# A change to a kernel

A Trainium2 kernel in Tile for eight cores. Each change is traced through the code before it is run; then its result is given, and at the end why.

## The inputs

From the reference program:

~~~python
D_MODEL = 1024
BATCH = 1
SEQ = 512
DEPTH = 2
N_A_LAYERS = DEPTH // 2
N_B_LAYERS = DEPTH - N_A_LAYERS
PLE_DIM = 256
SSM_DIM = D_MODEL
SSM_GROUP_DIM = 16
SSM_GROUPS = SSM_DIM // SSM_GROUP_DIM
SSM_STATE = 64
SSM_CHUNK = 128
N_HEADS = 8
HEAD_DIM = 64
Q_BLOCK = 128
REL_BUCKETS = 32
REL_MAX_EXACT = REL_BUCKETS // 2
REL_MAX_DIST = 128
D_FF = 2816
CONV_WIDTH = 3
NEG_INF = -1e30
EPS = 1e-6
kernel_name = "yoco_s5_diffattn_convffn_hybrid"
~~~

The reference program's inputs, by name, type and shape, before any split over the cores:

~~~text
x: bfloat16 [1, 512, 1024]
p: bfloat16 [2, 1, 512, 256]
ssm_norm: bfloat16 [1, 1024]
ssm_w_in: bfloat16 [1, 1024, 1024]
ssm_log_dt: bfloat16 [1, 64]
ssm_lambda_re: bfloat16 [1, 64, 64]
ssm_lambda_im: bfloat16 [1, 64, 64]
ssm_b_re: bfloat16 [1, 64, 64, 16]
ssm_b_im: bfloat16 [1, 64, 64, 16]
ssm_c_re: bfloat16 [1, 64, 16, 64]
ssm_c_im: bfloat16 [1, 64, 16, 64]
ssm_d: bfloat16 [1, 1024]
ssm_w_glu: bfloat16 [1, 1024, 2048]
kv_norm: bfloat16 [1024]
kv_w: bfloat16 [1024, 2048]
k_norm: bfloat16 [64]
attn_norm: bfloat16 [1, 1024]
attn_w_q: bfloat16 [1, 1024, 1024]
q_norm: bfloat16 [1, 64]
lambda_q1: bfloat16 [1, 64]
lambda_k1: bfloat16 [1, 64]
lambda_q2: bfloat16 [1, 64]
lambda_k2: bfloat16 [1, 64]
subln: bfloat16 [1, 128]
attn_w_o: bfloat16 [1, 1024, 1024]
rel_bias: bfloat16 [32, 8]
ffn_norm: bfloat16 [2, 1024]
ffn_w_up: bfloat16 [2, 1024, 5632]
ffn_conv_w: bfloat16 [2, 3, 5632]
ffn_conv_b: bfloat16 [2, 5632]
ffn_w_down: bfloat16 [2, 2816, 1024]
ple_norm: bfloat16 [2, 1024]
ple_w_gate: bfloat16 [2, 1024, 1024]
ple_w_proj: bfloat16 [2, 256, 1024]
~~~

## The kernel

This version passes the check below. Parts that the changes do not touch are left out, as marked.

~~~python
import math
import random
import ml_dtypes
import numpy as np
import concourse.bass as bass
from concourse import mybir
from concourse.masks import make_identity
AF = mybir.ActivationFunctionType
ALU = mybir.AluOpType
AX = mybir.AxisListType
BF = mybir.dt.bfloat16
F32 = mybir.dt.float32
I32 = mybir.dt.int32
def _groups(side):
    out, cur = [], None
    for tok in side.replace("(", " ( ").replace(")", " ) ").split():
        if tok == "(":
            cur = []
        elif tok == ")":
            out.append(cur)
            cur = None
        elif cur is None:
# ... lines 23 to 47 left out
    def __init__(self, pool, shape, dtype, kw, space, bufs):
        self.pool, self.shape, self.dtype, self.kw, self.space = pool, list(shape), dtype, kw, space
        self.key = (pool.key, kw.get("tag") or kw["name"])
        self.bufs = bufs
        self.real = None
        self.F = int(np.prod(shape[1:]))
        self.idx = np.arange(shape[0] * self.F, dtype=np.int32).reshape(shape)
        self.users = []
        self.writes = []
        self.reads = []
    def __getitem__(self, i):
        return Ap_(self, self.idx[i], (("i", i),))
class Ap_:
    def __init__(self, tile, idx, chain):
        self.tile, self.idx, self.chain = tile, idx, chain
    @property
    def shape(self):
        return list(self.idx.shape)
    def _n(self, idx, step):
        return Ap_(self.tile, idx, self.chain + (step,))
    def __getitem__(self, i):
        return self._n(self.idx[i], ("i", i))
    def rearrange(self, p, **kw):
        return self._n(_np_rearrange(self.idx, p, kw), ("r", p, kw))
    def unsqueeze(self, d):
        return self._n(np.expand_dims(self.idx, d), ("u", d))
    def to_broadcast(self, shp):
        return self._n(np.broadcast_to(self.idx, shp), ("b", shp))
    def bitcast(self, dt):
        return self._n(self.idx, ("c", dt))
    def region(self):
        a = self.idx
        lo, hi = int(a[(0,) * a.ndim]), int(a[(-1,) * a.ndim])
        F = self.tile.F
        return lo // F, hi // F, lo % F, hi % F
    def real(self):
        t = self.tile
        if t.real is None:
            t.real = t.pool.real.tile(t.shape, t.dtype, **t.kw)
# ... lines 87 to 101 left out
    def __init__(self, real, bufs, space="sb"):
        self.real, self.bufs, self.space = real, bufs, space
        Pool_.n += 1
        self.key = Pool_.n
    def tile(self, shape, dtype, name, tag=None, bufs=None):
        kw = {"name": name}
        if tag:
            kw["tag"] = tag
        if bufs:
            kw["bufs"] = bufs
        return Tile_(self, shape, dtype, kw, self.space, bufs or self.bufs)
# ... lines 113 to 116 left out
    def __init__(self):
        self.ops = []
        self.bias = 0.0
        self.hold = None
        self.stage = 0
    def add(self, eng, emit, reads, writes, dur, lat, table=None, nbytes=0, remote=False):
# ... lines 123 to 127 left out
        o.bias = self.bias
# ... lines 129 to 145 left out
            if a.tile.space == "ps":
# ... lines 147 to 196 left out
        left = {id(t): len(t.users) for o in ops for t in o.tiles}
# ... lines 198 to 304 left out
def _real(a):
    return a.real() if isinstance(a, Ap_) else a
class Eng_:
    def __init__(self, sched, real, name):
        self.sched, self.eng, self.name = sched, real, name
# ... lines 310 to 323 left out
            def emit():
                return getattr(self.eng, meth)(*[_real(a) for a in args], **{k: _real(v) for k, v in kw.items()})
            return self.sched.add(self.name, emit, r, w, dur, lat, table, nb)
        return rec
    def cost(self, meth, w, r, args, kw):
# ... lines 329 to 336 left out
        psum = any(x.tile.space == "ps" for x in r + w)
# ... lines 338 to 349 left out
        if self.name == "ACT":
            table = None
            f = kw.get("func", args[2] if len(args) > 2 and meth == "activation" else None)
            if f == AF.Gelu_apprx_tanh:
                table = (11,)
            elif f == AF.Tanh:
                table = (0, 11)
            elif f == AF.Exp:
                table = (0,)
            elif f == AF.Sin:
                table = (9,)
            return 55.0 + n / 1.2 + 93.0 * ptr + (93.0 if kw.get("accum_out") is not None else 0), 130.0, table, 0
        rate = {"memset": 0.85, "tensor_scalar": 4.0}.get(meth, 1.8)
        return 90.0 + rate * n, 130.0, None, 0
EPS = 1e-6
NCH = 2
T = 512 // NCH
OW = T // 8
NK = T // 8
NT = T // 128
LAM_INIT = 0.8 - 0.6 * math.exp(-0.3)
MAGIC = 12582912.0
CB = 8000.0
NITER = 300
MT = [(0, 128), (128, 128), (256, 96)]
NA = 9 + 8 + 65
def input_shard_spec():
    g = ("core_a", "core_b", "hbm")
    return {
        "ssm_w_in": (None, None, g),
        "ssm_log_dt": (None, g),
        "ssm_lambda_re": (None, g, None),
        "ssm_lambda_im": (None, g, None),
        "ssm_b_re": (None, g, None, None),
        "ssm_b_im": (None, g, None, None),
        "ssm_c_re": (None, g, None, None),
        "ssm_c_im": (None, g, None, None),
        "ssm_d": (None, g),
        "attn_w_q": (None, None, g),
        "rel_bias": (None, g),
        "ffn_w_down": (None, g, None),
    }
def _bucket_onehot():
    n = 511 - np.arange(640)
    nn = np.maximum(n, 0)
    nf = np.maximum(nn, 16).astype(np.float32)
    large = 16 + (np.log(nf / np.float32(16)) / np.float32(math.log(8.0)) * np.float32(16)).astype(np.int32)
    large = np.minimum(large, 31)
    b = np.where(nn < 16, nn, large)
    oh = np.zeros((33, 640), np.float32)
    for z in range(640):
        oh[b[z] if n[z] >= 0 else 32, z] = 1.0
    return oh
def kernel(tc, ins, outs):
    nc = tc.nc
    from contextlib import ExitStack
    with ExitStack() as st:
        _build(tc, nc, ins, outs[0], st)
def _build(tc, nc, ins, out, st):
    sch = Sched_()
    V, S, G = Eng_(sch, nc.vector, "DVE"), Eng_(sch, nc.scalar, "ACT"), Eng_(sch, nc.gpsimd, "POOL")
    SP, SQ = Eng_(sch, nc.sync, "SP"), Eng_(sch, nc.scalar, "ACT")
    pid = nc.sync.partition_id()
    src = ins.__getitem__
    ang_const = np.zeros((128, NA), np.float32)
    ang_const[:, 0:9] = np.arange(9)
    ang_const[:, 9:17] = 7 - np.arange(8)
    ang_const[:, 17:NA] = np.arange(-1, 64)
    ang_dram = nc.inline_tensor(ang_const, name="angc")
    oh_dram = nc.inline_tensor(_bucket_onehot().astype(ml_dtypes.bfloat16), name="ohc")
    aid = np.zeros((128, 128), np.float32)
    aid[np.arange(128), 127 - np.arange(128)] = 1.0
    aid_dram = nc.inline_tensor(aid.astype(ml_dtypes.bfloat16), name="aidc")
    bs_dram = nc.dram_tensor("bias_scratch", (1, 640), BF)
    gate_dram = nc.dram_tensor("gate_scratch", (64, 1), BF)
    def sbp(name, bufs):
        return Pool_(st.enter_context(tc.sbuf_pool(name=name, bufs=bufs)), bufs)
    cpool, wpool, rpool, work = sbp("const", 1), sbp("wts", 1), sbp("recv", 1), sbp("work", 2)
    psum = Pool_(st.enter_context(tc.psum_pool(name="ps", bufs=7)), 7, "ps")
    wpsum = Pool_(st.enter_context(tc.psum_pool(name="wps", bufs=1)), 1, "ps")
    def ps(shape, dt=F32):
        return psum.tile(shape, dt, name="ps", tag="ps")
    BUFS = {"k4": 3, "k2": 11, "k1": 10, "h": 12, "x": 6}
    def wt(cls, shape, dt, name):
        return work.tile(shape, dt, name=name, tag=cls, bufs=BUFS[cls])
    def mmg(lst):
        rd, wr, dur = [], [], 0.0
        for x in lst:
            wr.append(x[0])
            rd += [x[1], x[2]]
            n = int(np.prod(x[2].shape[1:])) if x[3] != "T" else x[1].shape[0]
            f32 = x[1].tile.dtype == F32
            dur += max(27.0, n / 1.95 + 1.0) * (4 if f32 else 1)
        wr = list({(id(a.tile), a.region()): a for a in wr}.values())
        rd = list({(id(a.tile), a.region()): a for a in rd}.values())
        def emit():
            r_ = None
            for x in lst:
                if x[3] == "T":
                    kw = {"tile_position": x[4]} if len(x) > 4 else {}
                    r_ = nc.tensor.transpose(x[0].real(), x[1].real(), x[2].real(), **kw)
                else:
                    r_ = nc.tensor.matmul(x[0].real(), x[1].real(), x[2].real(), start=x[3], stop=x[4])
            return r_
        return sch.add("PE", emit, rd, wr, dur, 230.0)
    def acc(o, pairs):
        return [(o, l, r, i == 0, i == len(pairs) - 1) for i, (l, r) in enumerate(pairs)]
    gates = []
    def wload(o, i):
        gate = None
        if len(gates) > 1 or not gates:
            w = gates[-2] if gates else h0[:, NCH - 1]
            w0 = w[(slice(0, 1),) + (slice(0, 1),) * (len(w.shape) - 1)]
            n = len(gates)
            def emit():
                nc.sync.dma_start(out=gate_dram[n:n + 1, :], in_=w0.real().rearrange("p " + dims(w0) + " -> p (" + dims(w0) + ")"))
            gate = sch.add("SP", emit, [w0], [], 380.0, 0.0)
        ld = SP.dma_start(out=o, in_=i)
        if gate is not None:
            ld.deps.add(gate.idx)
        gates.append(o)
    def dims(a):
        return " ".join("abcd"[:len(a.shape) - 1])
    h0 = wt("k1", [128, NCH, 8, OW], BF, "h0")
    sch.bias = 2e6
    x_sb = wt("k2", [64, 1024], BF, "x_sb")
    for c in range(NCH):
        SP.dma_start(out=x_sb[c * 32:(c + 1) * 32, :], in_=src("x")[0, bass.ds(pid * OW + c * T, OW), :])
    sch.bias = 1e6
    PA = cpool.tile([16, 128], BF, name="PA")
    SQ.dma_start(out=PA[0:4, :], in_=src("ssm_lambda_re")[0].rearrange("(gp gl) p -> gp (gl p)", gl=2))
    SQ.dma_start(out=PA[4:8, :], in_=src("ssm_lambda_im")[0].rearrange("(gp gl) p -> gp (gl p)", gl=2))
    SQ.dma_start(out=PA[8:16, :], in_=src("ssm_norm")[0].rearrange("(k p) -> k p", p=128))
    ldt = cpool.tile([128, 4], BF, name="ldt")
    for gl in range(2):
        SP.dma_start(
            out=ldt[gl * 64:(gl + 1) * 64, :],
            in_=src("ssm_log_dt")[0].rearrange("(gp gl) -> gl gp", gl=2)[gl:gl + 1, :].partition_broadcast(64),
        )
    angt = cpool.tile([128, NA], F32, name="angt")
    SP.dma_start(out=angt[:], in_=ang_dram[:, :])
    Bt = cpool.tile([128, 2, 4, 16], BF, name="Bt")
    SP.dma_start(out=Bt[:, 0], in_=src("ssm_b_re")[0].rearrange("(gp gl) p c -> (gl p) gp c", gl=2))
    SP.dma_start(out=Bt[:, 1], in_=src("ssm_b_im")[0].rearrange("(gp gl) p c -> (gl p) gp c", gl=2))
    Cn = cpool.tile([128, 2, 2, 64], BF, name="Cn")
    SP.dma_start(out=Cn[:, 0, 0, :], in_=src("ssm_c_re")[0].rearrange("g c p -> (g c) p"))
    SP.dma_start(out=Cn[:, 1, 0, :], in_=src("ssm_c_im")[0].rearrange("g c p -> (g c) p"))
    G.tensor_copy(Cn[:, :, 1, :], Cn[:, :, 0, :])
    Win = wpool.tile([128, 8, 128], BF, name="Win")
    SP.dma_start(out=Win[:], in_=src("ssm_w_in")[0].rearrange("(k p) m -> p k m", p=128))
    sch.bias = 0.0
    dskb = cpool.tile([128, 4], BF, name="dskb")
    for jm in range(4):
        SP.dma_start(out=dskb[jm * 32:(jm + 1) * 32, :], in_=src("ssm_d")[0].rearrange("(gp c) -> c gp", gp=4))
    PR = cpool.tile([49, 128], BF, name="PR")
# ... lines 505 to 509 left out
    CR = cpool.tile([8, 2, 352], BF, name="CR")
    SP.dma_start(out=CR[0:6], in_=src("ffn_conv_w").ap().rearrange("l j (h m) -> (l j) h m", h=2)[:, :, bass.ds(pid * 352, 352)])
    SP.dma_start(out=CR[6:8], in_=src("ffn_conv_b").ap().rearrange("l (h m) -> l h m", h=2)[:, :, bass.ds(pid * 352, 352)])
    p_sb = cpool.tile([64, 2, 256], BF, name="p_sb")
    for c in range(NCH):
        SP.dma_start(out=p_sb[c * 32:(c + 1) * 32],
                     in_=src("p")[:, 0, bass.ds(pid * OW + c * T, OW), :].rearrange("l t d -> t l d"))
    gqk = cpool.tile([128, 2, 64], BF, name="gqk")
    SP.dma_start(out=gqk[:, 0, :], in_=src("q_norm")[0:1, :].partition_broadcast(128))
    SP.dma_start(out=gqk[:, 1, :], in_=src("k_norm").ap().rearrange("(o d) -> o d", o=1).partition_broadcast(128))
    lqk = cpool.tile([128, 4, 64], BF, name="lqk")
    for i, nm in enumerate(["lambda_q1", "lambda_q2", "lambda_k1", "lambda_k2"]):
        SP.dma_start(out=lqk[:, i, :], in_=src(nm)[0:1, :].partition_broadcast(128))
    rbb = cpool.tile([32, 1], BF, name="rbb")
    SP.dma_start(out=rbb[:], in_=src("rel_bias")[:, :])
    oh = cpool.tile([33, 640], BF, name="oh")
    SP.dma_start(out=oh[:], in_=oh_dram[:, :])
    aidb = cpool.tile([128, 128], BF, name="aidb")
    SP.dma_start(out=aidb[:], in_=aid_dram[:, :])
    idb = cpool.tile([128, 128], BF, name="idb")
    sch.bias = 3e6
    sch.add("POOL", lambda: make_identity(nc, idb[:].real()), [], [idb[:]], 500.0, 130.0)
    sch.bias = 0.0
    ones = cpool.tile([128, 128], BF, name="ones")
    V.memset(ones[:], 1.0)
    Ipad = cpool.tile([128, 4, 7, 32], BF, name="Ipad")
    V.memset(Ipad[:], 0.0)
    for q in range(4):
        V.tensor_copy(Ipad[q * 32:(q + 1) * 32, q, 3, :], idb[q * 32:(q + 1) * 32, q * 32:(q + 1) * 32])
    def cols(P_, n, nm):
        pcp = ps([128, 64], BF)
        mmg([(pcp[:, 0:n], P_[:, :] if len(P_.shape) == 2 else P_[:].rearrange("p a b -> p (a b)"), idb[0:n, 0:n], "T")])
        pc_ = pc if nm is None else cpool.tile([128, n], F32, name=nm)
        V.tensor_copy(pc_[:], pcp[:, 0:n])
        return pc_
    pa_ = cols(PA, 16, "pca")
    lr, li, g_ssm = pa_[:, 0:4], pa_[:, 4:8], pa_[:, 8:16]
    pc = cpool.tile([128, 49], F32, name="pc")
    g_ffn, g_ple = [pc[:, 0:8], pc[:, 8:16]], [pc[:, 16:24], pc[:, 24:32]]
    g_kv, g_at, g_sub = pc[:, 32:40], pc[:, 40:48], pc[:, 48:49]
    def small(shape, dt, name):
        return work.tile(shape, dt, name=name, tag=f"{name}{shape[1]}", bufs=3)
    def newton(v, n, mul=None):
        y = small([128, n], F32, "nw_y")
        a = small([128, n], F32, "nw_a")
        V.tensor_scalar(y[:].bitcast(I32), v.bitcast(I32), -0.5, 1597463007.0, ALU.mult, ALU.add)
        V.tensor_tensor(a[:], y[:], y[:], ALU.mult)
        V.tensor_tensor(a[:], a[:], v, ALU.mult)
        V.scalar_tensor_tensor(a[:], a[:], -10.0 / 3, a[:], ALU.add, ALU.mult)
        if mul is not None:
            ym = small([128, n], F32, "nw_m")
            V.tensor_tensor(ym[:], y[:], mul, ALU.mult)
            y = ym
        V.scalar_tensor_tensor(y[:], a[:], 5.0, y[:], ALU.add, ALU.mult)
        return y
    def norm(x, g, n, o):
        sq = wt("h" if n == OW else "k1", [128, 8, n], BF, "sq")
        S.activation(sq[:], x, AF.Square)
        pss = ps([128, n])
        mmg(acc(pss[:], [(ones[:], sq[:, k, :]) for k in range(8)]))
        v = small([128, n], F32, "nv")
        V.tensor_scalar(v[:], pss[:], 1.0 / 1024, EPS, ALU.mult, ALU.add)
        xg = x
        if g is not None:
            xgt = wt("k1" if n == OW else "k2", [128, 8, n], F32, "xg")
            (G if n == OW else V).tensor_tensor(xgt[:], x, g.unsqueeze(2).to_broadcast([128, 8, n]), ALU.mult)
            xg = xgt[:]
        y = newton(v[:], n)
        for i, oi in enumerate(o if isinstance(o, list) else [o]):
            sl = slice(i * OW, (i + 1) * OW)
            V.scalar_tensor_tensor(oi, xg[:, :, sl], 0.375, y[:, sl].unsqueeze(1).to_broadcast([128, 8, OW]),
                                   ALU.mult, ALU.mult)
    def rt(nm, shape):
        t = rpool.tile(shape, BF, name=nm)
        t.real = rpool.real.tile(shape, BF, name=nm)
        return t
    H = [[rt(f"H{s}_{c}", [128, 8, 8, OW]) for c in range(NCH)] for s in range(3)]
    H.append(H[1])
    GR = [rt(f"GR{c}", [128, 8, OW]) for c in range(NCH)]
    OR = [rt(f"OR{c}", [128, 8, OW]) for c in range(NCH)]
    RR = [[rt(f"RR{l}_{c}", [128, 8, 8, OW]) for c in range(NCH)] for l in range(1)]
    RR.append(RR[0])
    FR = [H[0][c][:].rearrange("p s k t -> p s (k t)") for c in range(NCH)]
    uniq = [t for row in H[:3] for t in row] + GR + OR + RR[0]
    cc = st.enter_context(tc.collective(replica_groups=[list(range(8))], shared_outs=[t.real[:] for t in uniq],
                                        sems=9 * NCH))
    sem_i = [0]
    def xch(dst, mine, kind):
        s = cc.sems[sem_i[0]]
        sem_i[0] += 1
        f = " ".join("abc"[:len(dst.shape) - 2])
        def emit():
            if kind == "ag":
                kw = {"repeat": f"R p {f} -> S p R {f}"}
            else:
                kw = {"rearrange": f"R p S {f} -> S p R {f}"}
            r_ = inc = cc.remote_dma_broadcast_einops(dst.real(), mine.real(), remote_sem=s, **kw)
            cc.wait_inc(s, inc, acquire=[dst.real()])
            return None
        nb = int(np.prod(dst.shape)) * 2
        return sch.add("POOL", emit, [mine], [dst], 60.0, 0.0, None, nb, True)
    sch.bias = 1e6
    xt = ps([128, 8, 64], BF)
    mmg([(xt[:, k, :], x_sb[:, k * 128:(k + 1) * 128], idb[0:64, 0:64], "T") for k in range(8)])
    xs = [None] * NCH
    norm(xt[:], g_ssm, 64, [h0[:, c] for c in range(NCH)])
    for c in range(NCH):
        x0 = wt("x", [128, 8, OW], F32, "x0")
        S.copy(x0[:], xt[:, :, c * OW:(c + 1) * OW])
        xs[c] = x0[:]
        sch.bias = 1e6 - 1e5 * c
        xch(H[0][c][:], h0[:, c], "ag")
    sch.bias = 0.0
    sch.stage = 1
    Wglu = wpool.tile([128, 8, 2048], BF, name="Wglu", tag="big")
    for k in range(8):
        wload(Wglu[:, k, :], src("ssm_w_glu")[0, k * 128:(k + 1) * 128, :])
    Wup, Wdn, Wg, Wp = [None] * 2, [None] * 2, [None] * 2, [None] * 2
    def load_ffn(l):
        Wup[l] = wpool.tile([128, 8, 2, 352], BF, name=f"Wup{l}", tag="Wup")
        for h in range(2):
            wload(Wup[l][:, :, h, :],
                  src("ffn_w_up")[l, :, bass.ds(pid * 352 + h * 2816, 352)].rearrange("(k p) m -> p k m", p=128))
        Wdn[l] = wpool.tile([128, 3, 1024], BF, name=f"Wdn{l}", tag="Wdn")
        wload(Wdn[l][:, 0:2, :], src("ffn_w_down")[l, 0:256, :].rearrange("(k p) m -> p k m", p=128))
        wload(Wdn[l][0:96, 2, :], src("ffn_w_down")[l, 256:352, :])
    def load_ple(l):
        Wg[l] = wpool.tile([128, 8, 1024], BF, name=f"Wg{l}", tag="Wg")
        Wp[l] = wpool.tile([128, 2, 1024], BF, name=f"Wp{l}", tag="Wp")
        wload(Wp[l][:], src("ple_w_proj")[l].rearrange("(k p) m -> p k m", p=128))
        for k in range(0, 8, 2):
            wload(Wg[l][:, k:k + 2, :], src("ple_w_gate")[l, k * 128:(k + 2) * 128, :].rearrange("(k p) m -> p k m", p=128))
    load_ffn(0)
    load_ple(0)
    sp_ = cpool
    dt = sp_.tile([128, 4], F32, name="dt")
    S.activation(dt[:], ldt[:], AF.Exp)
    lrdt = sp_.tile([128, 4], F32, name="lrdt")
    V.tensor_tensor(lrdt[:], lr, dt[:], ALU.mult)
    ph = sp_.tile([128, 4], F32, name="ph")
    V.tensor_tensor(ph[:], li, dt[:], ALU.mult)
    V.tensor_scalar(ph[:], ph[:], 1.0 / (2 * math.pi), None, ALU.mult)
    ph8 = sp_.tile([128, 4], F32, name="ph8")
    rnd = sp_.tile([128, 4], F32, name="rnd")
    V.tensor_scalar(ph8[:], ph[:], 8.0, None, ALU.mult)
    V.tensor_scalar(rnd[:], ph8[:], MAGIC, MAGIC, ALU.add, ALU.subtract)
    V.tensor_tensor(ph8[:], ph8[:], rnd[:], ALU.subtract)
    css = []
    for i, (p_, a, b) in enumerate(((ph, 0, 17), (ph8, 17, NA))):
        n = b - a
        ang = wt("k2", [128, 2, 4, n], F32, "ang")
        ct = wt("k2", [128, 4, n], F32, "ct")
        csi = sp_.tile([128, 2, 4, n], F32, name=f"cs{i}")
        css.append(csi)
        V.tensor_tensor(ang[:, 1], p_[:].unsqueeze(2).to_broadcast([128, 4, n]),
                        angt[:, a:b].unsqueeze(1).to_broadcast([128, 4, n]), ALU.mult)
        V.tensor_scalar(ct[:], ang[:, 1], MAGIC, MAGIC, ALU.add, ALU.subtract)
        V.tensor_tensor(ang[:, 1], ang[:, 1], ct[:], ALU.subtract)
        S.activation(ang[:, 0], ang[:, 1], AF.Abs)
        V.tensor_scalar(ang[:, 0], ang[:, 0], -1.0, 0.25, ALU.mult, ALU.add)
        S.activation(csi[:], ang[:], AF.Sin, scale=6.2831845)
    cs1, cs = css
    mg = sp_.tile([128, 4, 17], F32, name="mg")
    V.tensor_tensor(mg[:], lrdt[:].unsqueeze(2).to_broadcast([128, 4, 17]),
                    angt[:, 0:17].unsqueeze(1).to_broadcast([128, 4, 17]), ALU.mult)
    S.activation(mg[:], mg[:], AF.Exp)
    pw = sp_.tile([128, 4, 4, 17], F32, name="pw")
# ... lines 677 to 679 left out
    sm = sp_.tile([128, 10, 4], F32, name="sm")
# ... lines 681 to 695 left out
    def b16(a):
        return a.unsqueeze(2).to_broadcast([128, 4, 16])
    bb = sp_.tile([128, 2, 4, 16], F32, name="bb")
    tb = sp_.tile([128, 4, 4, 16], F32, name="tb")
# ... lines 700 to 705 left out
    Csel = sp_.tile([128, 2, 4, 16], F32, name="Csel")
    for ri in range(2):
        cp = ps([128, 4, 2, 16], BF)
        mmg([(cp[:].rearrange("p a b c -> p (a b c)"), Cn[:, ri].rearrange("p a b -> p (a b)"), idb[:], "T")])
        for gl in range(2):
            S.copy(Csel[gl * 64:(gl + 1) * 64, ri], cp[gl * 64:(gl + 1) * 64, :, gl, :])
    CA = sp_.tile([128, 4, 2, 12, 32], BF, name="CA", tag="t6")
    V.memset(CA[:], 0.0)
    PB = wt("k4", [128, 4, 2, 8, 32], BF, "PB")
    V.memset(PB[:], 0.0)
    Bz = wt("k4", [128, 4, 2, 7, 32], BF, "Bz")
    G.memset(Bz[:], 0.0)
    for gl in range(2):
        p0, p1 = gl * 64, gl * 64 + 64
        for ri in range(2):
            S.copy(Bz[p0:p1, :, ri, 3, gl * 16:gl * 16 + 16], bb[p0:p1, ri])
    def cplx(o, d0, nd, m, terms, op, eng):
        t = [wt("k2", [128, 4, nd, 16], F32, "cx") for i in range(2)]
        r = wt("k2", [128, 4, nd, 16], BF, "cr")
        for i, (a, b) in enumerate(terms):
            eng.tensor_tensor(
                t[i][:],
                pw[:, a, :, d0:d0 + nd].unsqueeze(3).to_broadcast([128, 4, nd, 16]),
                m[:, b].unsqueeze(2).to_broadcast([128, 4, nd, 16]),
                ALU.mult,
            )
        eng.tensor_tensor(r[:], t[0][:], t[1][:], op)
        for gl in range(2):
            p0, p1 = gl * 64, gl * 64 + 64
            S.copy(o(p0, p1, gl), r[p0:p1])
    for ri, (terms, op) in enumerate([(((0, 0), (1, 1)), ALU.subtract), (((0, 1), (1, 0)), ALU.add)]):
        cplx(lambda p0, p1, gl: PB[p0:p1, :, ri, :, gl * 16:gl * 16 + 16], 9, 8, bb, terms, op, V)
    for ri, (terms, op) in enumerate([(((0, 0), (1, 1)), ALU.subtract), (((2, 1), (3, 0)), ALU.add)]):
        cplx(lambda p0, p1, gl: CA[p0:p1, :, ri, 3:12, gl * 16:gl * 16 + 16], 0, 9, Csel, terms, op, V if ri else G)
    WB = sp_.tile([128, 4, 2, 2, 128], BF, name="WB", tag="t4")
    for gp in range(4):
        wp_ = ps([128, 2, 2, 128], BF)
        mmg([(wp_[:, jh, ri, :], PB[:, gp, ri, jh * 4:(jh + 1) * 4, :].rearrange("p a b -> p (a b)"), idb[:], "T")
             for jh in range(2) for ri in range(2)])
        (V.tensor_copy if gp % 2 else S.copy)(WB[:, gp], wp_[:])
    Tm = sp_.tile([128, 4, 2, 128], BF, name="Tm")
    DD = wt("k1", [128, 4, 128], BF, "DD")
    dsk = sp_.tile([128, 4], F32, name="dsk")
    G.tensor_copy(dsk[:], dskb[:])
    for gp in range(4):
        G.tensor_scalar(DD[:, gp, :], idb[:], dsk[:, gp:gp + 1], None, ALU.mult)
    for gp in range(4):
        tp = ps([128, 2, 128])
        mmg([(tp[:].rearrange("p a b -> p (a b)"), Bz[:, gp, ri, 3 - jm:7 - jm, :].rearrange("p a b -> p (a b)"),
              CA[:, gp, ri, 3 - jm:11 - jm, :].rearrange("p a b -> p (a b)"), jm + ri == 0, False)
             for jm in range(4) for ri in range(2)] + [(tp[:, 0, :], idb[:], DD[:, gp, :], False, True)])
        S.copy(Tm[:, gp], tp[:])
    R8 = sp_.tile([128, 2, 4, NK + 1], F32, name="R8")
    V.memset(R8[:, :, :, 0:1], 0.0)
    for ri in range(2):
        S.copy(R8[:, ri, :, 1:NK + 1], mg[:, :, 8:9].to_broadcast([128, 4, NK]))
    sch.stage = 2
    zprev = None
    for c in range(NCH):
        sch.bias = CB * (NCH - 1 - c)
        pu = ps([128, T])
        mmg(acc(pu[:], [(Win[:, k, :], H[0][c][:, :, k, :]) for k in range(8)]))
        U1 = wt("h", [128, 4, 2, NK], BF, "U1")
        puv = pu[:].rearrange("p (k jh jm) -> p jh jm k", jh=2, jm=4)
        S.copy(U1[:].rearrange("p jm jh k -> p jh jm k"), puv)
        pg = ps([128, 4, 2, NK])
        mmg([x for gp in range(4) for x in acc(
            pg[:, gp].rearrange("p a b -> p (a b)"),
            [(Ipad[:, gp, 3 - jm:7 - jm, :].rearrange("p a b -> p (a b)"), U1[:, jm].rearrange("p a b -> p (a b)"))
             for jm in range(4)])])
        U2 = wt("h", [128, 4, 2, NK], BF, "U2")
        S.copy(U2[:], pg[:])
        pS = ps([128, 2, 4, NK])
        mmg([x for gp in range(4) for ri in range(2) for x in acc(
            pS[:, ri, gp, :], [(WB[:, gp, jh, ri, :], U2[:, gp, jh, :]) for jh in range(2)])])
        k0 = NK * c
        ci, si = cs[:, 0, :, k0 + 1:k0 + 1 + NK], cs[:, 1, :, k0 + 1:k0 + 1 + NK]
        co, so = cs[:, 0, :, k0:k0 + NK], cs[:, 1, :, k0:k0 + NK]
        def b2(a):
            return a.unsqueeze(1).to_broadcast([128, 2, 4, NK])
        t1 = wt("k1", [128, 2, 4, NK], F32, "rt1")
        t2 = wt("k1", [128, 2, 4, NK], F32, "rt2")
        V.tensor_tensor(t1[:], pS[:], b2(ci), ALU.mult)
        V.tensor_tensor(t2[:], pS[:], b2(si), ALU.mult)
        zi = wt("k1", [128, 2, 4, NK + 1], F32, "zi")
        if c == 0:
            V.memset(zi[:, :, :, 0:1], 0.0)
# ... lines 793 to 795 left out
        V.tensor_tensor(zi[:, 1, :, 1:NK + 1], t1[:, 1], t2[:, 0], ALU.subtract)
        zo = wt("k1", [128, 2, 4, NK + 1], F32, "zo")
        V.tensor_tensor_scan(zo[:].rearrange("p a b c -> p (a b c)"), R8[:].rearrange("p a b c -> p (a b c)"),
                             zi[:].rearrange("p a b c -> p (a b c)"), 0.0, ALU.mult, ALU.add)
        zprev = zo
        u1 = wt("k1", [128, 2, 4, NK], F32, "ru1")
        u2 = wt("k1", [128, 2, 4, NK], F32, "ru2")
        V.tensor_tensor(u1[:], zo[:, :, :, 0:NK], b2(co), ALU.mult)
        G.tensor_tensor(u2[:], zo[:, :, :, 0:NK], b2(so), ALU.mult)
        X = wt("h", [128, 2, 4, NK], BF, "X")
        V.tensor_tensor(X[:, 0], u1[:, 0], u2[:, 1], ALU.subtract)
        V.tensor_tensor(X[:, 1], u1[:, 1], u2[:, 0], ALU.add)
        py = ps([128, 4, 2, NK])
        lst = []
        for gp in range(4):
            for jh in range(2):
# ... lines 812 to 814 left out
                for ri in range(2):
                    prs.append((CA[:, gp, ri, 4 + 4 * jh:8 + 4 * jh, :].rearrange("p a b -> p (a b)"), X[:, ri, gp, :]))
                lst += acc(py[:, gp, jh, :], prs)
        mmg(lst)
        Gy = wt("h", [128, 4, 2, NK], BF, "Gy")
        S.activation(Gy[:], py[:], AF.Gelu_apprx_tanh)
        po = ps([128, 4, 2, NK])
        mmg([(po[gp * 32:(gp + 1) * 32, jm].rearrange("p a b -> p (a b)"), idb[:, jm * 32:(jm + 1) * 32],
              Gy[:, gp].rearrange("p a b -> p (a b)"), True, True) for gp in range(4) for jm in range(4)])
        gs = wt("h", [128, 8, OW], BF, "gs")
        gv = gs[:].rearrange("p s t -> p (s t)").rearrange("p (k jh jm) -> p jh jm k", jh=2, jm=4)
        S.copy(gv, po[:].rearrange("p jm jh k -> p jh jm k"))
        o_ = xch(GR[c][:], gs[:], "a2a")
        if c == 0:
            gr0 = o_
    def gated(c, x, vp, gp_, last=False):
        if last:
            xb = wt("h", [128, 8, OW], BF, "xb")
            for f in (slice(0, 4), slice(4, 8)):
                th = wt("k1", [128, 4, OW], F32, "th")
                S.activation(th[:], gp_[:, f], AF.Tanh, scale=0.5)
                t = wt("k1", [128, 4, OW], F32, "gt")
                V.scalar_tensor_tensor(t[:], th[:], 1.0, vp[:, f], ALU.add, ALU.mult)
                V.scalar_tensor_tensor(xb[:, f], t[:], 0.5, x[:, f], ALU.mult, ALU.add)
            return xb
        th = wt("k1", [128, 8, OW], F32, "th")
        S.activation(th[:], gp_, AF.Tanh, scale=0.5)
        t = wt("k1", [128, 8, OW], F32, "gt")
        V.scalar_tensor_tensor(t[:], th[:], 1.0, vp, ALU.add, ALU.mult)
        xn = wt("x", [128, 8, OW], F32, "xn")
        V.scalar_tensor_tensor(xn[:], t[:], 0.5, x, ALU.mult, ALU.add)
        return xn
    def send_h(c, x, g, stage):
        h = wt("h", [128, 8, OW], BF, "h")
        norm(x, g, OW, h[:])
        return xch(H[stage][c][:], h[:], "ag")
    sch.hold = gr0
    sch.bias = 0.0
    cwp = ps([128, 6, 8], BF)
    mmg([(cwp[0:MT[m % 3][1], m, :], CR[:, m // 3, MT[m % 3][0]:MT[m % 3][0] + MT[m % 3][1]], idb[0:8, 0:8], "T")
         for m in range(6)])
    cw = cpool.tile([128, 6, 8], F32, name="cw")
    V.memset(cw[:], 0.0)
    for a in (0, 3):
        V.tensor_copy(cw[:, a:a + 2, :], cwp[:, a:a + 2, :])
        V.tensor_copy(cw[0:96, a + 2, :], cwp[0:96, a + 2, :])
    pT = cpool.tile([128, 2, 2, 64], BF, name="pT")
    ptp = ps([128, 2, 2, 64], BF)
    mmg([(ptp[:, l, k, :], p_sb[:, l, k * 128:(k + 1) * 128], idb[0:64, 0:64], "T") for l in range(2) for k in range(2)])
    V.tensor_copy(pT[:], ptp[:])
    cols(PR, 49, None)
    sch.hold = None
    sch.stage = 3
    for c in range(NCH):
        sch.bias = CB * (NCH - 1 - c)
        pv = [ps([128, 8, OW]), ps([128, 8, OW])]
        for half in (1, 0):
            for f0 in range(0, 8, 2):
                mmg([x for ft in range(f0, f0 + 2) for x in acc(
                    pv[half][:, ft, :],
                    [(Wglu[:, k, half * 1024 + ft * 128:half * 1024 + (ft + 1) * 128], GR[c][:, k, :]) for k in range(8)])])
        xs[c] = gated(c, xs[c], pv[0][:], pv[1][:])[:]
        send_h(c, xs[c], g_ffn[0], 1)
    sch.bias = 0.0
    sch.stage = 4
    big2 = wpool.tile([128, 8, 2048], BF, name="big2", tag="big")
    Wo = big2[:, 0:4, :].rearrange("p a (b m) -> p (a b) m", b=2)
    Wqkv = big2[:, 4:6, :].rearrange("p a b -> p (a b)")[:, 0:3072].rearrange("p (k j m) -> p k j m", k=8, j=3)
    wload(Wqkv[:, :, 0, :], src("attn_w_q")[0].rearrange("(k p) m -> p k m", p=128))
    for j in range(2):
        wload(Wqkv[:, :, 1 + j, :],
              src("kv_w")[:, bass.ds(pid * 128 + j * 1024, 128)].rearrange("(k p) m -> p k m", p=128))
    for k in range(0, 8, 2):
        wload(Wo[:, k:k + 2, :], src("attn_w_o")[0, k * 128:(k + 2) * 128, :].rearrange("(k p) m -> p k m", p=128))
    def ffn(l, stage):
        tl = small([128, 6, 2], F32, "tl")
        corr = small([128, 6, 2], F32, "corr")
        cr1 = small([128, 6], F32, "cr1")
        V.memset(tl[:], 0.0)
        w = [cw[:, :, 3 * l + j] for j in range(3)]
        for c in range(NCH):
            Hc = H[stage][c]
            sch.bias = CB * (NCH - 1 - c)
            if c:
                V.tensor_tensor(corr[:], tl[:], w[0].unsqueeze(2).to_broadcast([128, 6, 2]), ALU.mult)
                V.tensor_tensor(cr1[:], tl[:, :, 1], w[1], ALU.mult)
                V.tensor_tensor(corr[:, :, 0], corr[:, :, 0], cr1[:], ALU.add)
            act = wt("k2", [128, 3, T], BF, "act")
            for i in range(3):
                o_, n_ = MT[i]
                cb = wt("k2", [128, 2, T], F32, "cb")
                pu = [ps([128, T]), ps([128, T])]
                for h in range(2):
                    mmg(acc(pu[h][0:n_, :], [(Wup[l][:, k, h, o_:o_ + n_], Hc[:, :, k, :]) for k in range(8)]))
                for h in range(2):
                    m = 3 * h + i
                    S.activation(cb[0:n_, h, :], pu[h][0:n_, :], AF.Identity, scale=cw[0:n_, m, 3 * l + 2:3 * l + 3],
                                 bias=cw[0:n_, m, 6 + l:7 + l])
                for h in range(2):
                    m = 3 * h + i
                    for j in (1, 0):
                        d = 2 - j
                        V.scalar_tensor_tensor(cb[0:n_, h, d:T], pu[h][0:n_, 0:T - d], cw[0:n_, m, 3 * l + j:3 * l + j + 1],
                                               cb[0:n_, h, d:T], ALU.mult, ALU.add)
                if c:
                    V.tensor_tensor(cb[0:n_, :, 0:2], cb[0:n_, :, 0:2],
                                    corr[0:n_].rearrange("p (h i) t -> p h i t", h=2)[:, :, i, :], ALU.add)
                if c < NCH - 1:
                    for h in range(2):
                        V.tensor_copy(tl[0:n_, 3 * h + i, :], pu[h][0:n_, T - 2:T])
                ge = wt("h", [128, T], BF, "ge")
                S.activation(ge[0:n_, :], cb[0:n_, 0, :], AF.Gelu_apprx_tanh)
                V.tensor_tensor(act[0:n_, i, :], cb[0:n_, 1, :], ge[0:n_, :], ALU.mult)
            snd = wt("k4", [128, 8, 8, OW], BF, "snd")
            for f2 in range(4):
                pd = ps([128, 2, T])
                for fi in range(2):
                    ft = f2 * 2 + fi
                    mmg(acc(pd[:, fi, :], [(Wdn[l][0:MT[i][1], i, ft * 128:(ft + 1) * 128], act[0:MT[i][1], i, :]) for i in range(3)]))
                (V.tensor_copy if f2 == 1 else S.copy)(snd[:, :, f2 * 2:f2 * 2 + 2, :].rearrange("p s f t -> p f s t"),
                                                       pd[:].rearrange("p f (s t) -> p f s t", s=8))
            xch(RR[l][c][:], snd[:], "a2a")
    def ple(l, stage):
        first = None
        for c in range(NCH):
            sch.bias = CB * (NCH - 1 - c)
            pr = ps([128, 8, OW])
            mmg(acc(pr[:], [(idb[:], RR[l][c][:, r]) for r in range(8)]))
            x2 = wt("x", [128, 8, OW], F32, "x2")
            V.tensor_tensor(x2[:], xs[c], pr[:], ALU.add)
            h2 = wt("h", [128, 8, OW], BF, "h2")
            norm(x2[:], g_ple[l], OW, h2[:])
            pv = [ps([128, 8, OW]), ps([128, 8, OW])]
            mmg([x for ft in range(8) for x in acc(
                pv[0][:, ft, :],
                [(Wp[l][:, k, ft * 128:(ft + 1) * 128], pT[:, l, k, c * OW:(c + 1) * OW]) for k in range(2)])])
            for f0 in range(0, 8, 2):
                mmg([x for ft in range(f0, f0 + 2) for x in acc(
                    pv[1][:, ft, :], [(Wg[l][:, k, ft * 128:(ft + 1) * 128], h2[:, k, :]) for k in range(8)])])
            xs[c] = gated(c, x2[:], pv[0][:], pv[1][:], stage is None)[:]
            if stage is not None:
                o_ = send_h(c, xs[c], None, stage)
                if c == 0:
                    first = o_
        return first
    sch.bias = 0.0
    sch.stage = 5
    ffn(0, 1)
    load_ffn(1)
    sch.bias = 0.0
    sch.stage = 6
    sch.hold = gr0
    rb = cpool.tile([33, 1], BF, name="rb")
    V.memset(rb[:], -1e30)
    V.tensor_copy(rb[0:32, :], rbb[:])
    bvs = cpool.tile([1, 640], BF, name="bvs")
    for a, n in ((0, 512), (512, 128)):
        bp = ps([1, 512])
        mmg([(bp[0:1, 0:n], rb[:], oh[:, a:a + n], True, True)])
        S.copy(bvs[:, a:a + n], bp[0:1, 0:n])
    Mt = cpool.tile([128, 512], BF, name="Mt")
    bsa = bs_dram[:, :]
    bw = sch.add("SP", lambda: nc.sync.dma_start(out=bs_dram[:, :], in_=bvs[:].real()), [bvs[:]], [], 380.0, 0.0, None, 4000)
    br = sch.add("SP", lambda: nc.sync.dma_start(
        out=Mt[:].real(), in_=bass.AP(tensor=bsa.tensor, offset=bsa.offset, ap=[[1, 128], [1, 512]])),
        [], [Mt[:]], 380.0, 0.0, None, 131072)
    br.deps.add(bw.idx)
    for j, g in ((0, g_at), (1, g_kv), (2, g_kv)):
        G.tensor_tensor(Wqkv[:, :, j, :], Wqkv[:, :, j, :], g.unsqueeze(2).to_broadcast([128, 8, 128]), ALU.mult)
    gq = cpool.tile([128, 64], F32, name="gq")
    V.scalar_tensor_tensor(gq[:], gqk[:, 0], 0.125 * 0.140625, gqk[:, 1], ALU.mult, ALU.mult)
    sg = cpool.tile([128, 1], F32, name="sg")
# ... lines 987 to 989 left out
    h2_0 = ple(0, 2)
    sch.bias = 0.0
    load_ple(1)
    sch.stage = 8
    sch.hold = h2_0
    lp = cpool.tile([128, 2, 64], F32, name="lp")
    G.tensor_tensor(lp[:], lqk[:, 0:2], lqk[:, 2:4], ALU.mult)
    le = cpool.tile([128, 2], F32, name="le")
    V.tensor_reduce(le[:], lp[:], AX.X, ALU.add)
    S.activation(le[:], le[:], AF.Exp)
    nlam = cpool.tile([128, 1], F32, name="nlam")
# ... lines 1001 to 1003 left out
    qkT = cpool.tile([64, 4, 4, 128], BF, name="qkT", tag="t6")
    Vt = cpool.tile([128, 4, 128], BF, name="Vt")
    for c in range(NCH):
        sch.bias = CB * (NCH - 1 - c)
        os_ = wt("h", [128, 8, OW], BF, "os")
        pj = [ps([128, NT, 128]) for j in range(3)]
        sq = wt("k2", [128, NT, 2, 2, 64], F32, "sqq")
        for ti in range(NT):
            Hk = wt("k2", [128, 8, 4, OW], BF, "Hk")
            V.tensor_copy(Hk[:], H[2][c][:, ti * 4:(ti + 1) * 4].rearrange("p s k t -> p k s t"))
            mmg([x for j in range(3) for x in acc(
                pj[j][:, ti], [(Hk[:, k].rearrange("p a b -> p (a b)"), Wqkv[:, k, j]) for k in range(8)])])
        for j in range(2):
            S.activation(sq[:, :, j].rearrange("p t c d -> p t (c d)"), pj[j][:], AF.Square)
        S.copy(Vt[:, c * NT:(c + 1) * NT, :], pj[2][:])
        v4 = small([128, NT * 4], F32, "v4")
        V.tensor_reduce(v4[:], sq[:].rearrange("p t a b c -> p (t a b) c"), AX.X, ALU.add)
        V.tensor_scalar(v4[:], v4[:], 1.0 / 64, EPS, ALU.mult, ALU.add)
        y4 = newton(v4[:], NT * 4)
        for ti in range(NT):
# ... lines 1024 to 1026 left out
            for j in range(4):
# ... lines 1028 to 1030 left out
                else:
                    S.activation(qk[:, j], pqv[j], AF.Copy, scale=yj)
            pt = ps([64, 4, 128], BF)
            mmg([(pt[:, j, :], qk[:, j], idb[:], "T") for j in range(4)])
            S.copy(qkT[:, t], pt[:])
            n = (t + 1) * 128
            Pm = wt("k2", [128, 2, 512], BF, "Pm")
            nm = small([128, 2], F32, "nm")
            sums = small([128, 2], F32, "sums")
            def scores(o, cc_):
                return [(o, aidb[:], Mt[:, 384 - 128 * t:384 - 128 * t + n], True, False),
                        (o, qkT[:, t, cc_, :], qkT[:, 0:t + 1, 2 + cc_, :], False, True)]
            if t < 2:
                sp = ps([128, 2, 256])
                sps = [sp[:, cc_, 0:n] for cc_ in range(2)]
                mmg(scores(sps[0], 0) + scores(sps[1], 1))
                V.tensor_reduce(nm[:], sp[:, :, 0:n], AX.X, ALU.max, negate=True)
            else:
                sps = []
                for cc_ in range(2):
                    sp = ps([128, 512])
                    sps.append(sp[:, 0:n])
                    mmg(scores(sps[cc_], cc_))
                    V.tensor_reduce(nm[:, cc_:cc_ + 1], sps[cc_], AX.X, ALU.max, negate=True)
            for cc_ in range(2):
                S.activation(Pm[:, cc_, 0:n], sps[cc_], AF.Exp, bias=nm[:, cc_:cc_ + 1], accum_out=sums[:, cc_:cc_ + 1])
            rs = small([128, 2], F32, "rs")
            V.reciprocal(rs[:], sums[:])
            cf = small([128, 1], F32, "cf")
            V.tensor_scalar(cf[:], rs[:, 1:2], sums[:, 0:1], nlam[:], ALU.mult, ALU.mult)
            A = wt("k1", [128, 512], BF, "A")
            V.scalar_tensor_tensor(A[:, 0:n], Pm[:, 1, 0:n], cf[:], Pm[:, 0, 0:n], ALU.mult, ALU.add)
            pa = ps([128, 4, 128], BF)
            mmg([(pa[:, b, :], A[:, b * 128:(b + 1) * 128], idb[:], "T") for b in range(t + 1)])
            AT = wt("k1", [128, 4, 128], BF, "AT")
            (S.copy if ti else V.tensor_copy)(AT[:, 0:t + 1], pa[:, 0:t + 1])
            po = ps([128, 128])
            mmg(acc(po[:], [(AT[:, b, :], Vt[:, b, :]) for b in range(t + 1)]))
            so_ = wt("h", [128, 128], F32, "so_")
            v1 = small([128, 1], F32, "v1")
            S.activation(so_[:], po[:], AF.Square, scale=rs[:, 0:1], accum_out=v1[:])
            V.tensor_scalar(v1[:], v1[:], 1.0 / 128, EPS, ALU.mult, ALU.add)
            y1 = newton(v1[:], 1, rs[:, 0:1])
            on = wt("h", [128, 128], BF, "on")
            S.activation(on[:], po[:], AF.Copy, scale=y1[:])
            pt2 = ps([128, 128], BF)
            mmg([(pt2[:], on[:], idb[:], "T")])
# ... lines 1078 to 1081 left out
        sch.bias = CB * (NCH - 1 - c)
# ... lines 1083 to 1095 left out
        sch.bias = CB * (NCH - 1 - c)
# ... lines 1097 to 1108 left out
    warm_o = wpsum.tile([128, 512], F32, name="warm_o")
    def keep_warm(n):
        for _ in range(n):
            nc.tensor.matmul(warm_o[:, 0:128].real(), ones[:].real(), ones[:].real(), start=True, stop=True)
    E = mybir.EngineType
# ... lines 1114 to 1135 left out
~~~

## The check

Each version is built for the chip and then run in the instruction-level simulator with its race detector on. The run must end, and the outputs must be finite and agree with the reference within bounds. A version can fail by a data race, a semaphore race, a deadlock, NaN or inf, wrong values, a read of memory that it has not written, or a refusal by the build. The simulator fills memory that was never written with NaN and refuses most reads of bytes that still belong to an earlier tile. Tile gives a tile its slot at its first write; tiles of one tag take their slots in the order in which the code first writes them, while other ready work may be reordered; a deadlock over slots is found when the kernel is built.

## Change 1, to the kernel above

~~~diff
--- before.py
+++ after.py
@@ -370,7 +370,7 @@
 LAM_INIT = 0.8 - 0.6 * math.exp(-0.3)
 MAGIC = 12582912.0
 CB = 8000.0
-NITER = 300
+NITER = 60
 MT = [(0, 128), (128, 128), (256, 96)]
 NA = 9 + 8 + 65
 def input_shard_spec():
@@ -429,7 +429,7 @@
     wpsum = Pool_(st.enter_context(tc.psum_pool(name="wps", bufs=1)), 1, "ps")
     def ps(shape, dt=F32):
         return psum.tile(shape, dt, name="ps", tag="ps")
-    BUFS = {"k4": 3, "k2": 11, "k1": 10, "h": 12, "x": 6}
+    BUFS = {"k4": 3, "k2": 9, "k1": 10, "h": 12, "x": 6}
     def wt(cls, shape, dt, name):
         return work.tile(shape, dt, name=name, tag=cls, bufs=BUFS[cls])
     def mmg(lst):
@@ -641,6 +641,12 @@
             wload(Wg[l][:, k:k + 2, :], src("ple_w_gate")[l, k * 128:(k + 2) * 128, :].rearrange("(k p) m -> p k m", p=128))
     load_ffn(0)
     load_ple(0)
+    Wqkv_t = wpool.tile([128, 8, 3, 128], BF, name="Wqkv")
+    Wqkv = Wqkv_t[:]
+    wload(Wqkv[:, :, 0, :], src("attn_w_q")[0].rearrange("(k p) m -> p k m", p=128))
+    for j in range(2):
+        wload(Wqkv[:, :, 1 + j, :],
+              src("kv_w")[:, bass.ds(pid * 128 + j * 1024, 128)].rearrange("(k p) m -> p k m", p=128))
     sp_ = cpool
     dt = sp_.tile([128, 4], F32, name="dt")
     S.activation(dt[:], ldt[:], AF.Exp)
@@ -732,7 +738,7 @@
         eng.tensor_tensor(r[:], t[0][:], t[1][:], op)
         for gl in range(2):
             p0, p1 = gl * 64, gl * 64 + 64
-            S.copy(o(p0, p1, gl), r[p0:p1])
+            V.tensor_copy(o(p0, p1, gl), r[p0:p1])
     for ri, (terms, op) in enumerate([(((0, 0), (1, 1)), ALU.subtract), (((0, 1), (1, 0)), ALU.add)]):
         cplx(lambda p0, p1, gl: PB[p0:p1, :, ri, :, gl * 16:gl * 16 + 16], 9, 8, bb, terms, op, V)
     for ri, (terms, op) in enumerate([(((0, 0), (1, 1)), ALU.subtract), (((2, 1), (3, 0)), ALU.add)]):
@@ -863,6 +869,14 @@
     mmg([(ptp[:, l, k, :], p_sb[:, l, k * 128:(k + 1) * 128], idb[0:64, 0:64], "T") for l in range(2) for k in range(2)])
     V.tensor_copy(pT[:], ptp[:])
     cols(PR, 49, None)
+    Dg = [cpool.tile([128, 6, 3, 128], BF, name=f"Dg{l}") for l in range(2)]
+    us = [cpool.tile([128, 6, 2 + T], BF, name=f"us{c}") for c in range(NCH)]
+    def taps(l):
+        for m in (0, 3, 1, 4, 2, 5):
+            G.tensor_tensor(Dg[l][:, m], idb[:].unsqueeze(1).to_broadcast([128, 3, 128]),
+                            cw[:, m, 3 * l:3 * l + 3].unsqueeze(2).to_broadcast([128, 3, 128]), ALU.mult)
+    taps(0)
+    V.memset(us[0][:, :, 0:2], 0.0)
     sch.hold = None
     sch.stage = 3
     for c in range(NCH):
@@ -879,59 +893,36 @@
     sch.stage = 4
     big2 = wpool.tile([128, 8, 2048], BF, name="big2", tag="big")
     Wo = big2[:, 0:4, :].rearrange("p a (b m) -> p (a b) m", b=2)
-    Wqkv = big2[:, 4:6, :].rearrange("p a b -> p (a b)")[:, 0:3072].rearrange("p (k j m) -> p k j m", k=8, j=3)
-    wload(Wqkv[:, :, 0, :], src("attn_w_q")[0].rearrange("(k p) m -> p k m", p=128))
-    for j in range(2):
-        wload(Wqkv[:, :, 1 + j, :],
-              src("kv_w")[:, bass.ds(pid * 128 + j * 1024, 128)].rearrange("(k p) m -> p k m", p=128))
     for k in range(0, 8, 2):
         wload(Wo[:, k:k + 2, :], src("attn_w_o")[0, k * 128:(k + 2) * 128, :].rearrange("(k p) m -> p k m", p=128))
     def ffn(l, stage):
-        tl = small([128, 6, 2], F32, "tl")
-        corr = small([128, 6, 2], F32, "corr")
-        cr1 = small([128, 6], F32, "cr1")
-        V.memset(tl[:], 0.0)
-        w = [cw[:, :, 3 * l + j] for j in range(3)]
         for c in range(NCH):
             Hc = H[stage][c]
             sch.bias = CB * (NCH - 1 - c)
+            u_ = us[c]
             if c:
-                V.tensor_tensor(corr[:], tl[:], w[0].unsqueeze(2).to_broadcast([128, 6, 2]), ALU.mult)
-                V.tensor_tensor(cr1[:], tl[:, :, 1], w[1], ALU.mult)
-                V.tensor_tensor(corr[:, :, 0], corr[:, :, 0], cr1[:], ALU.add)
+                V.tensor_copy(u_[:, :, 0:2], us[c - 1][:, :, T:T + 2])
             act = wt("k2", [128, 3, T], BF, "act")
             for i in range(3):
                 o_, n_ = MT[i]
-                cb = wt("k2", [128, 2, T], F32, "cb")
-                pu = [ps([128, T]), ps([128, T])]
-                for h in range(2):
-                    mmg(acc(pu[h][0:n_, :], [(Wup[l][:, k, h, o_:o_ + n_], Hc[:, :, k, :]) for k in range(8)]))
+                pc_ = ps([128, 2, T])
                 for h in range(2):
                     m = 3 * h + i
-                    S.activation(cb[0:n_, h, :], pu[h][0:n_, :], AF.Identity, scale=cw[0:n_, m, 3 * l + 2:3 * l + 3],
-                                 bias=cw[0:n_, m, 6 + l:7 + l])
-                for h in range(2):
-                    m = 3 * h + i
-                    for j in (1, 0):
-                        d = 2 - j
-                        V.scalar_tensor_tensor(cb[0:n_, h, d:T], pu[h][0:n_, 0:T - d], cw[0:n_, m, 3 * l + j:3 * l + j + 1],
-                                               cb[0:n_, h, d:T], ALU.mult, ALU.add)
-                if c:
-                    V.tensor_tensor(cb[0:n_, :, 0:2], cb[0:n_, :, 0:2],
-                                    corr[0:n_].rearrange("p (h i) t -> p h i t", h=2)[:, :, i, :], ALU.add)
-                if c < NCH - 1:
-                    for h in range(2):
-                        V.tensor_copy(tl[0:n_, 3 * h + i, :], pu[h][0:n_, T - 2:T])
-                ge = wt("h", [128, T], BF, "ge")
-                S.activation(ge[0:n_, :], cb[0:n_, 0, :], AF.Gelu_apprx_tanh)
-                V.tensor_tensor(act[0:n_, i, :], cb[0:n_, 1, :], ge[0:n_, :], ALU.mult)
+                    pu = ps([128, T])
+                    mmg(acc(pu[0:n_, :], [(Wup[l][:, k, h, o_:o_ + n_], Hc[:, :, k, :]) for k in range(8)]))
+                    (V.tensor_copy if h else S.copy)(u_[0:n_, m, 2:2 + T], pu[0:n_, :])
+                    mmg(acc(pc_[0:n_, h, :], [(Dg[l][0:n_, m, j, 0:n_], u_[0:n_, m, j:j + T]) for j in (2, 1, 0)]))
+                ge = wt("k1", [128, T], F32, "ge")
+                S.activation(ge[0:n_, :], pc_[0:n_, 0, :], AF.Gelu_apprx_tanh, bias=cw[0:n_, i, 6 + l:7 + l])
+                V.scalar_tensor_tensor(act[0:n_, i, :], pc_[0:n_, 1, :], cw[0:n_, 3 + i, 6 + l:7 + l], ge[0:n_, :],
+                                       ALU.add, ALU.mult)
             snd = wt("k4", [128, 8, 8, OW], BF, "snd")
             for f2 in range(4):
                 pd = ps([128, 2, T])
                 for fi in range(2):
                     ft = f2 * 2 + fi
                     mmg(acc(pd[:, fi, :], [(Wdn[l][0:MT[i][1], i, ft * 128:(ft + 1) * 128], act[0:MT[i][1], i, :]) for i in range(3)]))
-                (V.tensor_copy if f2 == 1 else S.copy)(snd[:, :, f2 * 2:f2 * 2 + 2, :].rearrange("p s f t -> p f s t"),
+                (V.tensor_copy if f2 % 2 else S.copy)(snd[:, :, f2 * 2:f2 * 2 + 2, :].rearrange("p s f t -> p f s t"),
                                                        pd[:].rearrange("p f (s t) -> p f s t", s=8))
             xch(RR[l][c][:], snd[:], "a2a")
     def ple(l, stage):
@@ -961,6 +952,7 @@
     sch.stage = 5
     ffn(0, 1)
     load_ffn(1)
+    taps(1)
     sch.bias = 0.0
     sch.stage = 6
     sch.hold = gr0
~~~

### Trace

1. Hunks in order.
 (a) `NITER` 300 to 60.
 (b) `BUFS["k2"]` 11 to 9.
 (c) `Wqkv` becomes its own `wpool` tile [128,8,3,128] BF, loaded after `load_ple(0)`.
 (d) The `cplx` copies move from ACT to DVE.
 (e) New `cpool` tiles: `Dg0`, `Dg1` [128,6,3,128] and `us0`, `us1` [128,6,258], plus `taps(0)` and a memset of `us[0][:, :, 0:2]`.
 (f) `Wqkv` leaves `big2`.
 (g) `ffn` loses `tl`, `corr`, `cr1` and `cb`. It copies u into `us`, convolves by diagonal matmuls into `pc_` [128,2,256] F32, and moves `ge` to tag k1 as F32. The `snd` copies alternate engines.
 (h) `taps(1)` after `load_ffn(1)`.

2. (a) The name is read only in left-out lines (the search). By its name it is a search count. No operand takes its value in the printed lines.

3. (b) Do nine k2 slots suffice? `cplx` holds two `cx` and one `cr` per call. `ffn` now holds one `act` per trip, since `cb` is gone. The attention loop holds `sqq`, `Hk` and `Pm`, some per `ti`. No printed stretch needs nine tiles open before the oldest can be released.

4. Space, per partition.
 k2's largest tile is `cx`, 4*9*16*4 = 2304 bytes, so (b) frees 4608.
 Added: Wqkv 6144, Dg 2*4608 = 9216, us 2*3096 padded to 6208, in all 21568. The removed small tags free about 480. Net growth is about 16480.
 Before: rpool 24576+1024+1024+8192 = 34816. wpool 2048+32768+11264+6144+16384+4096 = 72704. Work classes 12288+25344+10560+6144+6144 = 60480, plus small tags near 4992. Const near 33728. The sum is about 206720, plus left-out tiles.
 After: about 223200. That lies below the 229376 active bytes and above 212992, the figure left when 16 KiB is set aside. The Trainium skill describes that reserve as the software descriptor ring. The ordinary DMAs here are issued by `nc.sync` and `nc.scalar`, and the printed lines do not show whether this build keeps the reserve. A refusal for space is a real possibility, left open.

5. (c),(f) Who writes `Wqkv` before the scaling `G.tensor_tensor(Wqkv[:, :, j, :], ...)`? Three `wload` calls write j = 0, 1, 2, the whole tile, under the same name. The gate counter: Wglu 8, ffn 4, ple 5, Wqkv 3, Wo 4, ffn 4, ple 5 gives 33, below the 64 rows of `gate_dram`. The rearranged target slice has the same rank as before. `big2` still holds `Wo` in rows 0:4, so nothing reads rows 4:6 now. Closed.

6. (d) `V.tensor_copy(o(p0, p1, gl), r[p0:p1])` copies SBUF to SBUF with equal start partitions, 0 or 64. `CA` and `PB` are memset first. Closed.

7. (e) `taps`: for m = 0, 3, 1, 4, 2, 5 the output is `Dg[l][:, m]`, [128,3,128]. `idb` is broadcast over taps and `cw[:, m, 3l:3l+3]` over columns. All operands are in SBUF, legal for GpSimd. `cw` is memset to zero and then filled, so partitions 96..127 of m = 2, 5 are defined. For l = 1 the columns are 3..5, also written. `Dg` is complete on all 128 partitions.

8. (g) Convolution index: column 2+t of `us` holds u[t]. The slice `u_[0:n_, m, j:j + T]` with j = 2 is the current value, j = 1 one back, j = 0 two back. The weights 3l+j match the removed code, where d = 2-j. The bias moves into Gelu's `bias=` and into the DVE add, at columns 6 and 7. Values agree up to bf16 rounding of u.

9. PSUM: `pc_` is 2*256*4 = 2048 bytes, one bank. The h = 0 group runs j = 2, 1, 0 to its end inside one `mmg`. Only afterwards may h = 1's start clear the bits. By the Trainium skill's PSUM page that clears bits, not data, so h = 0's sums survive. Both readers come after the writes on their halves, through Tile's dependencies. `pu` and `pc_` need few of the seven slots. `V.scalar_tensor_tensor` has one PSUM input, a pointer scalar and an SBUF F32 `ge`: legal.

10. Are all bytes of `us` that are read also written? For c = 0 the writes are:
 `V.memset(us[0][:, :, 0:2], 0.0)`: 128 partitions, six m, columns 0..1.
 `(V.tensor_copy if h else S.copy)(u_[0:n_, m, 2:2 + T], pu[0:n_, :])`: i = 0 gives m = 0, 3 on 128 partitions; i = 1 gives m = 1, 4 on 128; i = 2 has `MT[2] = (256, 96)`, so m = 2, 5 on partitions 0..95 only.
 Columns 2..257 of m = 2, 5 on partitions 96..127 receive nothing.
 The matmuls for i = 2 read `[0:96]`, so they stay within the written rows.

11. Then c = 1, l = 0: `V.tensor_copy(u_[:, :, 0:2], us[c - 1][:, :, T:T + 2])` reads 128 partitions, m = 0..5, columns 256..257 of `us[0]`. For m = 2 and 5, partitions 96..127, that is 32*2*2 = 128 elements no instruction has written. `us0` has its own name as its tag in `cpool`, with one buffer, and no memset covers those columns. The removed code had `V.memset(tl[:], 0.0)` before its partial fills, and that line went with the block.

12. Does the copied junk reach an output? It lands in `us[1][96:128, 2 and 5, 0:2]`, and c = 1's matmul for i = 2 takes partitions 0..95. The values would not spread, so finite outputs alone would not expose it. The read itself is still of unwritten memory, which the check names as a failure. It happens on every schedule, as the copy's range is fixed in the code.

13. Second pass, l = 1: `us[0]` columns 0..1 keep their zeros, as only the memset writes them. Overwriting columns 2..257 waits for earlier readers under Tile. `taps(1)` precedes `ffn(1)` in code order, and the tracked dependency orders its writes before the reads. (h) closes.

14. Weighing: the tail copy's read of 32 unwritten partitions is certain on every schedule once the kernel runs. A space refusal would come earlier but hangs on a reserve the printed lines do not settle. A classification as NaN on the way is a third possibility. The forecast is a refused read of never-written memory at the first c = 1 trip of `ffn(0, 1)`.

Verdict before the run: it reads memory that it has not written, or goes out of bounds (chance of passing: 8 in 100).

### Result

The version was refused by the build.

~~~text
ValueError: Not enough space for pool "work" with 58.96875 kb per partition, max_allocated=0 in MemoryType.SB. There was 48.84375 kb per partition left
Pool allocated at kernel.py:482
~~~

## Trying a fix

Step 4 counted this overflow. Pool "work" needs 58.96875 kb and finds 48.84375: 10.125 kb, 10368 bytes, short. `Dg0` and `Dg1` live in turn and can share 4608; both `us` fit 4096-byte k4 slots, freeing 6208. The tail needs the zeros that steps 10 and 11 miss.

~~~diff
--- before.py
+++ after.py
@@ -870,6 +870,5 @@
     V.tensor_copy(pT[:], ptp[:])
     cols(PR, 49, None)
-    Dg = [cpool.tile([128, 6, 3, 128], BF, name=f"Dg{l}") for l in range(2)]
-    us = [cpool.tile([128, 6, 2 + T], BF, name=f"us{c}") for c in range(NCH)]
+    Dg = [cpool.tile([128, 6, 3, 128], BF, name=f"Dg{l}", tag="Dg") for l in range(2)]
     def taps(l):
         for m in (0, 3, 1, 4, 2, 5):
@@ -877,5 +876,4 @@
                             cw[:, m, 3 * l:3 * l + 3].unsqueeze(2).to_broadcast([128, 3, 128]), ALU.mult)
     taps(0)
-    V.memset(us[0][:, :, 0:2], 0.0)
     sch.hold = None
     sch.stage = 3
@@ -900,7 +898,11 @@
             Hc = H[stage][c]
             sch.bias = CB * (NCH - 1 - c)
-            u_ = us[c]
+            u_ = wt("k4", [128, 6, 2 + T], BF, "us")
             if c:
-                V.tensor_copy(u_[:, :, 0:2], us[c - 1][:, :, T:T + 2])
+                V.tensor_copy(u_[:, :, 0:2], prev[:, :, T:T + 2])
+            else:
+                for a in (0, T):
+                    V.memset(u_[:, :, a:a + 2], 0.0)
+            prev = u_
             act = wt("k2", [128, 3, T], BF, "act")
             for i in range(3):
~~~

The patch frees 4608 + 6208 = 10816 bytes, 448 more than the shortage. The k4 order us, snd, us, snd fits three slots: the fourth tile takes the first one's slot, whose last reads come earlier in the code. `taps(1)` follows all reads of `Dg0`. Zeroed tail columns cover partitions 96..127 of m = 2 and 5. The main risks are left-out lines and the nine k2 slots. Chance of passing: 80 in 100.

The patched version passed the check.

The patched version builds and passes the check, so the freed bytes are enough. It was not run on a chip. The patch cures the fault and keeps the change's parts. It gives up overlap: `taps(1)` waits for the reads of `Dg0`. No run tested the zeroed tail columns or either space saving alone.

## Why change 1 failed

The deciding rule is the build's space limit: the padded slots of all pools together must fit what is usable in a partition. The Trainium skill's page on SBUF puts that at about 208 KiB on trn2, 212992 bytes. Less the trace's sums for the other three pools, 49152 + 78848 + 34816, that leaves 50176 bytes for "work". The message gives 50016, 160 bytes less. Before the change the kernel stood near 206720 by the trace's sums, and the margin of some 6270 bytes was what protected it. A net growth of about 16480 is more than that margin.

On a chip. The build refuses this version, so no program exists and nothing reaches a chip.

The trace in hindsight. Step 4 went wrong, though its sums were good. Its terms give 60480 - 4608 + 4992 - 480 = 60384 for "work", which is the message's figure exactly, though it did not write that sum out. It then wrote that "the printed lines do not show whether this build keeps the reserve" and left the refusal open. The skill's SBUF size table subtracts that reserve from the active bytes on trn2, so 223200 against 212992 already pointed to a refusal.

Step 14 followed the error by ranking a run-time read above a build check. A refused build runs nothing.

The fault of steps 10 to 12 stands in the failing version's code: `us[c - 1][:, :, T:T + 2]` takes partitions 96 to 127 of m = 2 and 5, which no line writes. It is a likely second fault, but no run showed it. The patched version does not have it: `V.memset(u_[:, :, a:a + 2], 0.0)` with a = T covers those bytes.

To carry over. When a change adds SBUF tiles to a nearly full kernel, sum the padded bytes of all pools open at once against the roughly 208 KiB usable on trn2, not the 224 KiB active. Count a total above it as a build refusal, which comes before any fault at run time.
